# A change to a kernel

A Trainium2 kernel in Tile. Each change is traced through the code before it is run; then its result is given, and at the end why.

## The inputs

From the reference program:

~~~python
D_MODEL = 1024
BATCH = 1
SEQ = 256
DEPTH = 2
N_MIXERS = 2
N_SSM_LAYERS = (DEPTH + 1) // 2
N_ATTN_LAYERS = DEPTH // 2
SSM_WIDTH = D_MODEL
SSM_GROUP = 16
SSM_GROUPS = SSM_WIDTH // SSM_GROUP
SSM_STATE = 64
DT_MIN = 1e-3
DT_MAX = 1e-1
HEAD_DIM = 128
N_HEADS = D_MODEL // HEAD_DIM
ATTN_WIDTH = N_HEADS * HEAD_DIM
ROT_DIM = HEAD_DIM // 4
ROPE_THETA = 500000.0
MOBA_BLOCK = 256
MOBA_TOPK = 3
Q_CHUNK = 128
NORM_EPS = 1e-6
CHUNK = 64
SUB_CHUNK = 16
POOL_WIDTH = 512
POOL_GROUPS = 4
POOL_WINDOWS = (2, 4, 8, 16)
POOL_GROUP_DIM = POOL_WIDTH // POOL_GROUPS
HGRN_HEADS = 4
HGRN_EXPAND = 128
HGRN_HEAD_DIM = 128
HGRN_FORGET = HGRN_HEADS * HGRN_EXPAND
HGRN_INPUT = HGRN_HEADS * HGRN_HEAD_DIM
N_BRANCHES = 2
D_IN = POOL_WIDTH + 2 * HGRN_FORGET + 2 * HGRN_INPUT + N_BRANCHES * D_MODEL
D_FF = 2816
EPS = 1e-6
_drawn_inputs = setup_inputs
def setup_inputs(seed=0):
    out = dict(first_inputs(seed))
    for name, value in second_inputs(seed + 1).items():
        if name != "x":
            out[name + "_2"] = value
    return out
def setup_inputs(seed=0):
    import zlib
    import numpy as np
    out = dict(_drawn_inputs(seed))
    spreads = {}
    factors = {'norm_g': 5.89,
     'ssm_a_re': 8.0,
     'ssm_b_re': 3.524,
     'ssm_b_im': 3.595,
     'ssm_c_re': 3.57,
     'ssm_c_im': 3.528,
     'ssm_b_glu': 8.0,
     'attn_q_gain': 8.0,
     'attn_k_gain': 8.0,
     'lb_logits_2': 183.042,
     'hgrn_norm_2': 192.795,
     'ffn1_norm_2': 8.0,
     'ffn1_w_gate_2': 3.776,
     'ffn1_w_up_2': 3.54,
     'ffn1_w_down_2': 3.532,
     'mix_norm_2': 32.544,
     'pool_scale_2': 64.0,
     'ffn2_norm_2': 8.0,
     'ffn2_w_gate_2': 3.787,
     'ffn2_w_up_2': 3.546,
     'ffn2_w_down_2': 3.543}
    for name, (base, spread) in spreads.items():
        noise = np.random.default_rng([zlib.crc32(name.encode()), seed]).standard_normal(out[name].shape)
        drawn = base * np.exp(spread * noise) if base else spread * noise
        out[name] = __import__('jax').numpy.asarray(drawn.astype(out[name].dtype))
    for name, factor in factors.items():
        out[name] = (out[name] * factor).astype(out[name].dtype)
    return out
~~~

## The kernel

This version passes the check below. Parts that the changes do not touch are left out, as marked.

~~~python
# ... lines 1 to 4 stand in the diff
from concourse import mybir
F32 = mybir.dt.float32
F32R = mybir.dt.float32r
I32 = mybir.dt.int32
U8 = mybir.dt.uint8
AF = mybir.ActivationFunctionType
ALU = mybir.AluOpType
AX = mybir.AxisListType
PSUM = bass.MemoryType.PSUM
P = 128
T = 256
D = 1024
KC = D // P
EPS = 1e-6
NEG = -3.0e38
LARGE = -1.0e30
TAIL = 2
class Core:
    def __init__(self, tc, ctx):
        self.tc = tc
        self.nc = tc.nc
        self.const = ctx.enter_context(tc.tile_pool(name="const", bufs=1))
        self.wp = ctx.enter_context(tc.tile_pool(name="wp", bufs=4))
        self.ap = ctx.enter_context(tc.tile_pool(name="ap", bufs=1))
        self.ps = ctx.enter_context(tc.tile_pool(name="ps", bufs=4, space=PSUM))
        self.n = 0
# ... lines 31 to 36 stand in the diff
        return self.ap.tile(shape, dtype, tag="e", name=self.name(name), bufs=8)
    def f(self, shape, name, dtype=F32):
        return self.ap.tile(shape, dtype, tag="f", name=self.name(name), bufs=5)
    def big(self, shape, name, dtype=F32):
        return self.ap.tile(shape, dtype, tag="big", name=self.name(name), bufs=1)
    def s(self, shape, name, bufs=4):
        return self.ap.tile(shape, F32, tag="s", name=self.name(name), bufs=8)
    def psum(self, tag, shape, name):
        return self.ps.tile(shape, F32, tag=tag, name=self.name(name), bufs=4)
    def raw(self, src, kc, cols):
        raw = self.wp.tile([P, kc, cols], F32, tag="raw", name=self.name("raw"), bufs=3)
        self.nc.sync.dma_start(raw, src.rearrange("(c p) n -> p c n", p=P))
        return raw
    def slab(self, src, kc, cols):
        nc = self.nc
        raw = self.raw(src, kc, cols)
        hi = self.wp.tile([P, kc, cols], F32R, tag="whi", name=self.name("whi"))
        lo = self.wp.tile([P, kc, cols], F32R, tag="wlo", name=self.name("wlo"))
        nc.scalar.copy(hi, raw)
        nc.vector.tensor_tensor(lo, raw, hi.bitcast(F32), op=ALU.subtract)
# ... lines 57 to 63 left out
    def gemm(self, w, x, kc, col=0):
        acc = self.psum("ps", [P, 2, T], "g")
        for m in range(2):
            c0 = col + m * P
# ... lines 68 to 71 left out
    def gemm_tok(self, w, x, kc):
        acc = self.psum("ps", [P, 2, 256], "gt")
# ... lines 74 to 83 left out
        nc.scalar.activation(hi, x, AF.Copy, scale=g)
# ... lines 85 to 90 left out
        for _ in range(3):
# ... lines 92 to 95 left out
    def col_stats(self, sq, blocks, n):
        nc = self.nc
        st = self.psum("acc", [P, blocks, 2], "st")
# ... lines 99 to 103 left out
    def rows(self, col, blocks):
        ps = self.psum("acc", [P, blocks * P], "row")
        for b in range(blocks):
            self.nc.tensor.matmul(ps[:, b * P:(b + 1) * P], col[:, b:b + 1].broadcast_to([P, P]), self.ident,
                                  start=True, stop=True)
        return ps
    def squares(self, h):
        nc = self.nc
        a = self.f([P, 2, T], "sqa")
        nc.scalar.square(a, h[:, 0:2])
        for k in range(2, KC, 2):
            b = self.f([P, 2, T], "sqb")
            nc.scalar.square(b, h[:, k:k + 2])
            nc.vector.tensor_add(a, a, b)
        nc.vector.tensor_add(a[:, 0], a[:, 0], a[:, 1])
        return a[:, 0]
    def rstd(self, sq, half=False):
        col = self.col_stats(sq, 2, D)
        ps = self.rows(col, 2)
        r = self.ap.tile([P, T], F32, tag="rstd", name=self.name("rstd"), bufs=2)
        self.nc.vector.tensor_copy(r, ps)
        if half:
            r2 = self.ap.tile([P, T], F32, tag="rstd", name=self.name("rstd2"), bufs=2)
            self.nc.scalar.mul(r2, ps, 0.5)
            return col, r, r2
        return col, r
# ... lines 130 to 137 left out
def ffn(K, h, g, w_gate, w_up, w_down):
    nc = K.nc
    NP = w_gate.shape[1] // 256
    xg = K.normed(h, g)
    sq = K.squares(h)
    acc = [K.psum("acc", [P, 2, T], "acc") for _ in range(3)]
    hid = []
    R = None
    def down(j, mp, w, first, last):
        for m in range(2):
            for k in range(2):
                c0 = (2 * mp + m) * P
                K.mm3(acc[mp][:, m], [a[:, k, c0:c0 + P] for a in w], [hid[j][:, i, k] for i in range(2)],
                      first and m == 0 and k == 0, last and m == 1 and k == 1)
    for j in range(NP):
        wg = K.slab(w_gate[:, j * 256:(j + 1) * 256], KC, 256)
        pg = K.gemm(wg, xg, KC)
        if R is None:
            _, R, R05 = K.rstd(sq, True)
            acc.append(K.psum("acc", [P, 2, T], "acc"))
        wu = K.slab(w_up[:, j * 256:(j + 1) * 256], KC, 256)
        pu = K.gemm(wu, xg, KC)
        t = K.f([P, 2, T], "ft")
        nc.vector.tensor_tensor(t, pg, bc2(R), op=ALU.mult)
        nc.scalar.activation(t, t, AF.Silu)
# ... lines 163 to 165 left out
        hid.append(hh)
        if 1 <= j <= NP - TAIL:
            w = K.slab(w_down[(j - 1) * 256:j * 256, :], 2, D)
            for mp in range(4):
                down(j - 1, mp, w, j == 1, False)
    w = [K.slab(w_down[j * 256:(j + 1) * 256, :], 2, D) for j in range(NP - TAIL, NP)]
    for mp in range(4):
        for i, j in enumerate(range(NP - TAIL, NP)):
            down(j, mp, w[i], False, j == NP - 1)
        t = K.f([P, 2, T], "ft")
        nc.vector.tensor_tensor(t, acc[mp], bc2(R05), op=ALU.mult)
        nc.vector.tensor_add(h[:, 2 * mp:2 * mp + 2], h[:, 2 * mp:2 * mp + 2], t)
G = 64
NS = 64
CH = 16
# ... lines 181 to 421 stand in the diff
            for i in range(2):
# ... lines 423 to 459 stand in the diff
            for q in range(4):
                dst, src = y[32 * q:32 * q + 32, 2 * b:2 * b + 2, t], yy[32 * t:32 * t + 32, :, q]
                if t == q:
                    nc.scalar.copy(dst, src)
                elif (t + q) % 2:
# ... lines 465 to 478 stand in the diff
        acc = K.gemm(w, (yhi, ylo), KC)
        t = K.f([P, 2, T], "gl")
        for m in range(2):
            nc.scalar.activation(t[:, m], acc[:, m], AF.Sigmoid, bias=b_glu[:, 2 * s + m:2 * s + m + 1])
        ms = slice(2 * s, 2 * s + 2)
        V.tensor_tensor(t, t, yf[:, ms], op=ALU.mult)
        V.tensor_tensor(t, t, zf[:, ms], op=ALU.mult)
        K.split(ohi[:, ms], olo[:, ms], t)
    for s in range(4):
        w = K.slab(w_out[:, s * 256:(s + 1) * 256], KC, 256)
        acc = K.gemm(w, (ohi, olo), KC)
        for m in range(2):
            hv = h[:, 2 * s + m].rearrange("p (j t) -> p j t", t=L)
            V.tensor_tensor(hv, acc[:, m].rearrange("p (t j) -> p j t", t=L), hv, op=ALU.add)
H = 8
RH = 16
def rope_tables(K, cos_sin, gain, name):
    V = K.nc.vector
    gb = K.s([P, 2, RH], "gb")
    K.nc.gpsimd.dma_start(gb, gain[0:2 * RH].rearrange("(o a c) -> o a c", o=1, a=2).broadcast_to([P, 2, RH]))
    col = K.c([P, 1], name + "c")
    K.nc.gpsimd.dma_start(col, gain.rearrange("(p o) -> p o", o=1))
    V.memset(col[0:2 * RH], 1.0)
    tab = K.c([P, 2, 2, 2, RH], name + "t")
    for cs in range(2):
        for half in range(2):
            V.tensor_tensor(tab[:, cs, half], cos_sin[:, cs], gb[:, half][:, None, :].broadcast_to([P, 2, RH]), op=ALU.mult)
    return tab, col
def attention(K, h, g, w_in, q_rope, k_rope, w_out):
    nc = K.nc
    V = nc.vector
    xg = K.normed(h, g)
    sq = K.squares(h)
    qk = K.big([P, 2, 2, D], "qk")
# ... lines 513 to 515 left out
    v = K.e([P, 2, D], "v")
    z = K.e([P, H, T], "z")
    R = None
    for which, (dst, (tab, gcol)) in enumerate(((qT, q_rope), (kT, k_rope))):
        ss = K.s([P, 2, H], "ss")
        for s in range(4):
            w = K.slab(w_in[:, which * D + s * 256:which * D + (s + 1) * 256], KC, 256)
            acc = K.gemm_tok(w, xg, KC)
            if R is None:
                col, R = K.rstd(sq)
# ... lines 526 to 531 left out
        ms = K.s([P, 2 * H], "ms")
        V.tensor_scalar(ms, ss.rearrange("p t h -> p (t h)"), 1.0 / P, EPS, op0=ALU.mult, op1=ALU.add)
        rs = K.rsqrt(ms, 2 * H)
        x = qk[:, which]
        for tt in range(2):
# ... lines 537 to 543 left out
        V.tensor_tensor(m[0], x1, tb(0, 0), op=ALU.mult)
        V.tensor_tensor(m[1], x2, tb(1, 1), op=ALU.mult)
        V.tensor_tensor(m[2], x2, tb(0, 1), op=ALU.mult)
        V.tensor_tensor(m[3], x1, tb(1, 0), op=ALU.mult)
        V.tensor_tensor(x1, m[0], m[1], op=ALU.subtract)
        V.tensor_tensor(x2, m[2], m[3], op=ALU.add)
        for hh in range(0, H, 2):
            tp = K.psum("acc", [P, 2, 2, P], "tp")
# ... lines 552 to 557 left out
        acc = K.gemm_tok(w, xg, KC)
        for tt in range(2):
            nc.scalar.activation(v[:, tt, s * 256:(s + 1) * 256], acc[:, tt], AF.Copy, scale=col[:, tt:tt + 1])
    scale = float(P) ** -0.5
    pts = []
    for hd in range(H):
# ... lines 564 to 567 left out
        V.tensor_tensor(p, sp, causal, op=ALU.add)
# ... lines 569 to 578 left out
        tp = K.psum("acc", [P, 3 * P], "ptp")
        for i in range(3):
            nc.tensor.transpose(tp[:, i * P:(i + 1) * P], p[:, i * P:(i + 1) * P], K.ident)
        pt = K.f([P, 3 * P], "pt")
# ... lines 583 to 590 left out
    for s in range(4):
        w = K.slab(w_in[:, 3 * D + s * 256:3 * D + (s + 1) * 256], KC, 256)
        acc = K.gemm(w, xg, KC)
        zz = z[:, 2 * s:2 * s + 2]
        V.tensor_tensor(zz, acc, bc2(R), op=ALU.mult)
# ... lines 596 to 603 left out
        acc = K.gemm(w, (ohi, olo), KC)
# ... lines 605 to 608 left out
PAD = 16
def lower_bounds(K, logits):
    nc = K.nc
    V = nc.vector
# ... lines 613 to 628 left out
    V.tensor_scalar(omb, omb, 0.0, None, op0=ALU.max)
# ... lines 630 to 633 left out
        V.tensor_scalar(z, x, 0.0, LARGE, op0=ALU.is_le, op1=ALU.mult)
        V.tensor_add(out[:, i], t, z)
    return [None, out]
def hgrn_pair(K, hp, q, k, b, v, at):
    nc = K.nc
    V = nc.vector
# ... lines 640 to 642 left out
    def diag(pt, masks, lhs=None):
        ps = K.psum("acc", [P, 2, 2, P], "lv")
# ... lines 645 to 655 left out
    for n, s in enumerate((1, 2, 4, 8, 16, 32)):
        E = K.f([P, 2 * T], "E")
# ... lines 658 to 681 left out
    ps = diag(E, None)
    for i in range(2):
        nc.scalar.copy(atd[i][0:64, :, 64:P], ps[0:64, i, :, 64:P])
    ps = K.psum("acc", [P, 2, P], "cr")
# ... lines 686 to 694 left out
def hybrid(K, h, g, w_in, pool_w, pool_scale, lb, hgrn_norm, w_pool, w_hgrn, w_out):
    nc = K.nc
    V = nc.vector
    xg = K.normed(h, g)
    sq = K.squares(h)
    work = K.e([P, HH * 3 * P + 2 * T], "at")
    at = work[:, 0:HH * 3 * P].rearrange("p (h t) -> p h t", h=HH)
# ... lines 702 to 711 left out
    pw = K.f([P, 4, P], "pw")
    nc.gpsimd.dma_start(pw, pool_w.rearrange("g c d -> c g d"))
    R = None
    def proj(col):
        return K.gemm(K.slab(w_in[:, col:col + 256], KC, 256), xg, KC)
    for s in range(2):
        acc = proj(512 + 256 * s)
        if R is None:
            col, R = K.rstd(sq)
        qs = q[:, 2 * s:2 * s + 2]
        V.tensor_tensor(qs, acc, bc2(R), op=ALU.mult)
        nc.scalar.activation(qs, qs, AF.Silu)
    for s in range(2):
        acc = proj(1024 + 256 * s)
        sl = slice(2 * s, 2 * s + 2)
        z, l1 = K.f([P, 2, T], "fz"), K.f([P, 2, T], "l1")
        V.tensor_tensor(z, acc, bc2(R), op=ALU.mult)
        nc.scalar.activation(l1, z, AF.Abs)
        nc.scalar.activation(l1, l1, AF.Exp, scale=-1.0)
# ... lines 731 to 750 left out
        acc = K.gemm_tok(K.slab(w_in[:, 1536 + 256 * s:1792 + 256 * s], KC, 256), xg, KC)
        for tt in range(2):
# ... lines 753 to 755 left out
    for hp in range(2):
        o = hgrn_pair(K, hp, q, k, b, v, at)
        s2 = K.f([P, 2, T], "osq")
# ... lines 759 to 762 left out
        rs = K.col_stats(s2.rearrange("p i t -> p (i t)"), 4, P)
        rp = K.rows(rs, 4)
# ... lines 765 to 769 left out
        acc = proj(256 * s)
        V.tensor_tensor(u[:, 2 * s:2 * s + 2, PAD:], acc, bc2(R), op=ALU.mult)
    for s in range(2):
        acc = proj(2048 + 256 * s)
        V.tensor_tensor(og[:, 2 * s:2 * s + 2], acc, bc2(R), op=ALU.mult)
    gt = K.big([P, 2, KC, T], "gt")
    for s in range(8):
        acc = proj(2560 + 256 * s)
        V.tensor_tensor(gt[:, s // 4, 2 * (s % 4):2 * (s % 4) + 2], acc, bc2(R), op=ALU.mult)
    nc.scalar.activation(og, og, AF.Silu)
    for hp in range(2):
        sl = slice(2 * hp, 2 * hp + 2)
# ... lines 782 to 786 left out
    for i, w in enumerate(WINDOWS):
        nxt = K.e([P, 4, PAD + T], "ws")
        sh = w // 2
        n = PAD - w + 1
        V.tensor_add(nxt[:, i:, w - 1:], prev[:, i:, w - 1:], prev[:, i:, w - 1 - sh:PAD + T - sh])
        V.scalar_tensor_tensor(dd[:, i], nxt[:, i, PAD:], 1.0 / w, u[:, i, PAD:], op0=ALU.mult, op1=ALU.subtract)
        t = K.s([P, PAD], "pe")
        V.tensor_tensor(t, nxt[:, i, PAD:2 * PAD], K.inv[:, i], op=ALU.mult)
        V.tensor_tensor(dd[:, i, 0:PAD], t, u[:, i, PAD:2 * PAD], op=ALU.subtract)
        prev = nxt
    for i in range(0, 4, 2):
        pp = K.psum("acc", [P, 2, T], "pp")
        for j in range(2):
            nc.tensor.matmul(pp[:, j], pw[:, i + j], dd[:, i + j], start=True, stop=True)
# ... lines 801 to 805 left out
    for s in range(2):
        wa = K.slab(w_pool[:, s * 512:(s + 1) * 512], 4, 512)
        wb = K.slab(w_hgrn[:, s * 512:(s + 1) * 512], 4, 512)
        for i in range(2):
            pa = K.gemm(wa, [pl[:, j] for j in range(2)], 4, 256 * i)
            pb = K.gemm(wb, [hn[:, j] for j in range(2)], 4, 256 * i)
            sl = slice(4 * s + 2 * i, 4 * s + 2 * i + 2)
            V.tensor_tensor(gt[:, 0, sl], gt[:, 0, sl], pa, op=ALU.mult)
            V.tensor_tensor(gt[:, 1, sl], gt[:, 1, sl], pb, op=ALU.mult)
            V.tensor_add(gt[:, 0, sl], gt[:, 0, sl], gt[:, 1, sl])
            K.split(mhi[:, sl], mlo[:, sl], gt[:, 0, sl])
    for s in range(4):
        acc = K.gemm(K.slab(w_out[:, s * 256:(s + 1) * 256], KC, 256), (mhi, mlo), KC)
        sl = slice(2 * s, 2 * s + 2)
# ... lines 820 to 826 stand in the diff
    for k in range(0, KC, 2):
        tp = K.psum("acc", [P, 2, 2, P], "xp")
        for i in range(2):
            for tt in range(2):
                nc.tensor.transpose(tp[:, i, tt], xt[tt][:, (k + i) * P:(k + i + 1) * P], K.ident)
        nc.vector.tensor_copy(h[:, k:k + 2], tp.rearrange("p i t c -> p i (t c)"))
    return h
def store(K, h, g, out, norm=True):
    nc = K.nc
    if norm:
        sq = K.squares(h)
        col = K.col_stats(sq, 2, D)
        xg = K.e([P, KC, T], "xg")
        for k in range(KC):
            nc.scalar.activation(xg[:, k], h[:, k], AF.Copy, scale=g[:, k:k + 1])
    else:
        xg = h
        col = K.s([P, 2], "col")
        nc.vector.memset(col, 1.0)
    ot = [K.f([P, D], "ot") for _ in range(2)]
    for k in range(0, KC, 4):
        for tt in range(2):
            tp = K.psum("acc", [P, 4, P], "op")
            for i in range(4):
                nc.tensor.transpose(tp[:, i], xg[:, k + i, tt * P:(tt + 1) * P], K.ident)
            nc.vector.tensor_scalar(ot[tt][:, k * P:(k + 4) * P], tp.rearrange("p i c -> p (i c)"), col[:, tt:tt + 1],
                                    None, op0=ALU.mult)
            nc.sync.dma_start(out[tt * P:(tt + 1) * P, k * P:(k + 4) * P], ot[tt][:, k * P:(k + 4) * P])
def constants():
    p = np.arange(P)
    masks = np.zeros((P, 7, P), np.float32)
    masks[p, 0, p] = 1
    for n in range(6):
        s = 1 << n
        first = (p // s) % 2 == 0
        masks[:, n + 1] = first[:, None] & ~first[None, :] & (p[:, None] // (2 * s) == p[None, :] // (2 * s))
    causal = np.zeros((P, 3, P), np.float32)
    causal[:, 0] = causal[:, 2] = np.where(p[None, :] <= p[:, None], 0.0, NEG)
    half = 16
    freq = np.float32(500000.0) ** (-(np.arange(half, dtype=np.float32) * np.float32(2.0)) / np.float32(32))
    ang = np.arange(T, dtype=np.float32)[:, None] * freq.astype(np.float32)[None, :]
    rope = np.stack([np.cos(ang), np.sin(ang)]).astype(np.float32).reshape(2, 2, P, half).transpose(2, 0, 1, 3)
    inv = np.zeros((P, 4, PAD), np.float32)
    for i, w in enumerate(WINDOWS):
        inv[:, i] = 1.0 / np.minimum(np.arange(1, PAD + 1), w).astype(np.float32)
    eye32 = np.tile(np.eye(32, dtype=np.float32), (4, 1))
    return {"k_ident": np.eye(P, dtype=np.float32), "k_eye32": eye32, "k_masks": masks,
            "k_causal": causal.reshape(P, 3 * P), "k_rope": np.ascontiguousarray(rope), "k_inv": inv}
ROWS = {"ssm_b_glu": 8, "ffn1_norm_2": 16, "mix_norm_2": 16, "ffn2_norm_2": 16, "pool_scale_2": 8, "hgrn_norm_2": 8,
        "final_norm_2": 8}
def body(tc, I, out, ctx, only=None):
    K = Core(tc, ctx)
    nc = K.nc
# ... lines 880 to 895 stand in the diff
        rows = K.f([n, P], "rows")
        at = 0
        for name, m in ROWS.items():
            src = I[name].rearrange("l (m p) -> (l m) p", p=P) if len(I[name].shape) == 2 else I[name].rearrange("(m p) -> m p", p=P)
            nc.gpsimd.dma_start(rows[at:at + m], src)
            at += m
        ps = K.psum("acc", [P, n], "rows")
        nc.tensor.transpose(ps, rows, K.ident[:n, :n])
        cols = K.c([P, n], "cols")
        nc.vector.tensor_copy(cols, ps)
        at = 0
        for name, m in ROWS.items():
            col[name] = cols[:, at:at + m]
            at += m
        K.masks = K.c([P, 7, P], "masks", U8)
        mf = K.f([P, 7, P], "mf")
        K.rope = K.c([P, 2, 2, 16], "rope")
        K.inv = K.c([P, 4, PAD], "inv")
        for t, name in ((mf, "masks"), (K.rope, "rope"), (K.inv, "inv")):
            nc.gpsimd.dma_start(t, I["k_" + name])
        nc.gpsimd.tensor_copy(K.masks, mf)
        K.lbs = lower_bounds(K, I["lb_logits_2"])
        K.qr = rope_tables(K, K.rope, I["attn_q_gain"][0], "qr")
        K.kr = rope_tables(K, K.rope, I["attn_k_gain"][0], "kr")
    def at(name, l, n):
        return col[name][:, l * n:(l + 1) * n]
# ... lines 922 to 930 stand in the diff
    for l in range(2):
        if on(f"ffn1_{l}"):
            ffn(K, h, at("ffn1_norm_2", l, 8), I["ffn1_w_gate_2"][l], I["ffn1_w_up_2"][l], I["ffn1_w_down_2"][l])
        if on(f"mix_{l}"):
            hybrid(K, h, at("mix_norm_2", l, 8), I["w_in_2"][l], I["pool_w_2"][l], at("pool_scale_2", l, 4), K.lbs[l],
                   at("hgrn_norm_2", l, 4), I["w_pool_proj_2"][l], I["w_hgrn_proj_2"][l], I["w_out_2"][l])
        if on(f"ffn2_{l}"):
            ffn(K, h, at("ffn2_norm_2", l, 8), I["ffn2_w_gate_2"][l], I["ffn2_w_up_2"][l], I["ffn2_w_down_2"][l])
    store(K, h, col["final_norm_2"], out[0], only is None)
def kernel(**inputs):
    import concourse.bacc as bacc
    from concourse.bass_utils import run_bass_kernel_spmd
    nc = bacc.Bacc("TRN2", target_bir_lowering=False, num_devices=1)
    arrays = {k: np.ascontiguousarray(v) for k, v in inputs.items()}
    arrays.update(constants())
    arrays = {f"in_{k}_dram": v for k, v in arrays.items()}
    aps = {k[3:-5]: nc.dram_tensor(k, v.shape, mybir.dt.from_np(v.dtype), kind="ExternalInput").ap()
           for k, v in arrays.items()}
    out = nc.dram_tensor("out_0_dram", (1, T, D), F32, kind="ExternalOutput").ap()
    with tile.TileContext(nc) as tc, ExitStack() as ctx:
# ... lines 951 to 953 left out
~~~

## The check

Each version is built for the chip and then run in the instruction-level simulator with its race detector on. The run must end, and the outputs must be finite and agree with the reference within bounds. A version can fail by a data race, a semaphore race, a deadlock, NaN or inf, wrong values, a read of memory that it has not written, or a refusal by the build. The simulator fills memory that was never written with NaN and refuses most reads of bytes that still belong to an earlier tile. Tile gives a tile its slot at its first write; tiles of one tag take their slots in the order in which the code first writes them, while other ready work may be reordered; a deadlock over slots is found when the kernel is built. The race detector takes semaphore waits and drains, with what follows from them, as order. Queue order serves between TensorE's matmuls and transposes, except in the row-tile case below; on another engine it does not order a compute instruction's write after an earlier compute instruction's read, whatever the distance. It also counts as data races, when nothing orders them, two engines on one PSUM bank and 32-partition quadrant, reads included; two matmuls from different row tiles of one tiling mode into one bank and quadrant; and two Pool instructions in which different Q7 cores both read or both write the same 16 partitions, the cores being counted from each operand's start partition. A wait on an engine's compute instruction covers its earlier compute instructions. Most reads of SBUF or PSUM bytes last written under another tensor's name are refused, padding included.

## Change 1, to the kernel above

~~~diff
--- before.py
+++ after.py
@@ -1,4 +1,4 @@
-from contextlib import ExitStack
+from contextlib import ExitStack, contextmanager
 import numpy as np
 import concourse.bass as bass
 import concourse.tile as tile
@@ -31,6 +31,12 @@
     def name(self, s):
         self.n += 1
         return f"{s}_{self.n}"
+    @contextmanager
+    def after(self, *ins):
+        with ExitStack() as st:
+            for i in ins:
+                st.enter_context(self.tc.issue_after(i.ins))
+            yield
     def c(self, shape, name, dtype=F32):
         return self.const.tile(shape, dtype, tag=name, name=name)
     def e(self, shape, name, dtype=F32):
@@ -181,241 +187,291 @@
 L = 4
 J = T // L
 NPR = G // 2
-def ssm_params(K, a_re, a_im, log_dt):
-    nc = K.nc
-    prm = K.f([NPR, 3, P], "prm")
-    nc.scalar.dma_start(prm[:, 0], a_re.rearrange("(q g) p -> q (g p)", g=2))
-    nc.scalar.dma_start(prm[:, 1], a_im.rearrange("(q g) p -> q (g p)", g=2))
-    ldt = K.s([NPR, 2], "ldt")
-    nc.scalar.dma_start(ldt, log_dt.rearrange("(q g) -> q g", g=2))
-    return prm, ldt
-def ssm_tables(K, prm, ldt, raw, cin, dsk, bx):
+def ssm(K, x, g, w_in, a_re, a_im, log_dt, b_re, b_im, c_re, c_im, d_skip, w_glu, rest, b_glu, w_out):
     nc = K.nc
     V = nc.vector
+    ws = []
+    def load():
+        s = len(ws)
+        ws.append(K.raw(w_in[:, s * 256:(s + 1) * 256], KC, 256))
+    xt = [K.f([P, D], "xt") for _ in range(2)]
+    prm = K.f([NPR, 3, P], "prm")
+    ldt = K.s([NPR, 2], "ldt")
+    nc.scalar.dma_start(prm[:, 0], a_re.rearrange("(q g) p -> q (g p)", g=2))
+    nc.sync.dma_start(xt[0], x[0:P])
+    nc.scalar.dma_start(prm[:, 1], a_im.rearrange("(q g) p -> q (g p)", g=2))
+    nc.sync.dma_start(xt[1], x[P:T])
+    nc.scalar.dma_start(ldt, log_dt.rearrange("(q g) -> q g", g=2))
+    gcol = K.c([P, 2, KC], "norm_g")
+    nc.scalar.dma_start(gcol, g.rearrange("l (m p) -> p l m", p=P))
+    load()
+    raw = K.e([P, 2, 2, NPR, CH], "bc")
+    for i, b in enumerate((b_re, b_im)):
+        nc.sync.dma_start(raw[:, 0, i], b.rearrange("(q g) p c -> (g p) q c", g=2))
+    load()
+    cin = K.e([P, 2, KC, 2, NS], "cin")
+    for i, c in enumerate((c_re, c_im)):
+        nc.sync.dma_start(cin[:, i, :, 0], c.rearrange("(m g) c p -> (g c) m p", m=KC))
+    load()
+    dsk = K.s([P, KC], "dsk")
+    nc.gpsimd.dma_start(dsk, d_skip.rearrange("(m c) -> c m", c=P))
+    bx = [K.e([P, 2, 8, L, 2 * CH], "bx") for _ in range(4)]
     for i in range(4):
         nc.gpsimd.memset(bx[i], 0.0)
     nc.gpsimd.tensor_copy(cin[:, :, :, 1], cin[:, :, :, 0])
+    cx = K.e([P, 2, NPR, 2 * CH], "cx")
+    nc.gpsimd.memset(cx, 0.0)
+    cp = [[K.wp.tile([P, 16, L, 2 * CH], F32, tag="wlo", name=K.name("cp")) for _ in range(2)] for _ in range(2)]
+    for i in range(2):
+        for hf in range(2):
+            nc.gpsimd.memset(cp[i][hf], 0.0)
     V.tensor_copy(prm[:, 2].rearrange("q (g p) -> q g p", g=2), ldt[:, :, None].broadcast_to([NPR, 2, NS]))
     pt = K.psum("acc", [P, 3, NPR], "pt")
     for i in range(3):
         nc.tensor.transpose(pt[:, i], prm[:, i], K.ident[:NPR, :NPR])
+    h = K.h
+    for k in range(0, KC, 2):
+        tp = K.psum("acc" if k < 4 else "ps", [P, 2, 2, P], "xp")
+        for i in range(2):
+            for tt in range(2):
+                nc.tensor.transpose(tp[:, i, tt], xt[tt][:, (k + i) * P:(k + i + 1) * P], K.ident)
+        nc.scalar.copy(h[:, k:k + 2], tp.rearrange("p i t c -> p i (t c)"))
+    xg = K.e([P, KC, T], "xg")
+    for k in range(KC):
+        nc.scalar.activation(xg[:, k], h[:, k], AF.Copy, scale=gcol[:, 0, k:k + 1])
+    sq = []
+    for k in range(0, KC, 2):
+        sq.append(K.f([P, 2, T], "sq") if k < 4 else K.e([P, 2, T], "sq"))
+        nc.scalar.square(sq[-1], h[:, k:k + 2])
+    def proj(s):
+        w = ws[s]
+        acc = K.psum("ps", [P, 2, T], "g")
+        for m in range(2):
+            for k in range(KC):
+                nc.tensor.matmul(acc[:, m], w[:, k, m * P:(m + 1) * P], xg[:, k], start=k == 0, stop=k == KC - 1)
+        return acc
+    us = [proj(0)]
     pr = K.f([P, 24, NPR], "pr")
     n = [0]
     def new():
         n[0] += 1
         return pr[:, n[0] - 1]
     lr, li, dt = new(), new(), new()
-    V.tensor_copy(pr[:, 0:3], pt)
-    t0, t1, t2 = (new() for _ in range(3))
+    t0, t1, t2, mag, em, th, r, sn, cm = (new() for _ in range(9))
+    ar, ai, fr, fi, nr, den = (new() for _ in range(6))
     MAGIC = 12582912.0
-    def horner(out, x, coef):
-        V.tensor_scalar(out, x, coef[-1], None, op0=ALU.mult)
+    apow = [K.ap.tile([P, 4, NPR], F32, tag="apow", name=K.name("apow"), bufs=4) for _ in range(4)]
+    stat = []
+    def tt(out, a, b, op=ALU.mult):
+        V.tensor_tensor(out, a, b, op=op)
+    def ts(out, a, s1, s2, op0=ALU.mult, op1=ALU.add):
+        V.tensor_scalar(out, a, s1, s2, op0=op0, op1=op1)
+    def stt(out, a, s, b, op0=ALU.mult, op1=ALU.add):
+        V.scalar_tensor_tensor(out, a, s, b, op0=op0, op1=op1)
+    def horner(out, v, coef):
+        V.tensor_scalar(out, v, coef[-1], None, op0=ALU.mult)
         for c in coef[-2::-1]:
-            V.scalar_tensor_tensor(out, out, c, x, op0=ALU.add, op1=ALU.mult)
-    def expm1(x, two, em):
-        V.tensor_scalar(x, x, 88.0, -87.0, op0=ALU.min, op1=ALU.max)
-        V.tensor_scalar(t0, x, 1.4426950408889634, MAGIC, op0=ALU.mult, op1=ALU.add)
+            yield
+            stt(out, out, c, v, ALU.add, ALU.mult)
+    def expm1(v, two):
+        ts(v, v, 88.0, -87.0, ALU.min, ALU.max)
+        yield
+        ts(t0, v, 1.4426950408889634, MAGIC)
+        yield
         V.tensor_scalar(t0, t0, -MAGIC, None, op0=ALU.add)
-        V.scalar_tensor_tensor(t1, t0, -0.693359375, x, op0=ALU.mult, op1=ALU.add)
-        V.scalar_tensor_tensor(t1, t0, 2.12194440054690583e-4, t1, op0=ALU.mult, op1=ALU.add)
-        horner(em, t1, [1.0, 1 / 2, 1 / 6, 1 / 24, 1 / 120, 1 / 720, 1 / 5040, 1 / 40320])
-        V.tensor_scalar(two.bitcast(I32), t0, 127.0, 8388608.0, op0=ALU.add, op1=ALU.mult)
-    mag, em, th, r, sn, cm = (new() for _ in range(6))
-    expm1(dt, t2, em)
-    V.scalar_tensor_tensor(dt, em, 1.0, t2, op0=ALU.add, op1=ALU.mult)
-    V.tensor_tensor(mag, lr, dt, op=ALU.mult)
-    expm1(mag, t2, em)
-    V.scalar_tensor_tensor(mag, em, 1.0, t2, op0=ALU.add, op1=ALU.mult)
-    V.tensor_tensor(em, em, t2, op=ALU.mult)
-    V.scalar_tensor_tensor(em, t2, -1.0, em, op0=ALU.add, op1=ALU.add)
-    V.tensor_tensor(th, li, dt, op=ALU.mult)
-    V.tensor_scalar(t0, th, 0.15915494309189535, MAGIC, op0=ALU.mult, op1=ALU.add)
-    V.tensor_scalar(t0, t0, -MAGIC, None, op0=ALU.add)
-    V.scalar_tensor_tensor(r, t0, -6.28125, th, op0=ALU.mult, op1=ALU.add)
-    V.scalar_tensor_tensor(r, t0, -0.0019350051879882812, r, op0=ALU.mult, op1=ALU.add)
-    V.scalar_tensor_tensor(r, t0, -3.0199159819842837e-07, r, op0=ALU.mult, op1=ALU.add)
-    V.tensor_scalar(r, r, 0.5, None, op0=ALU.mult)
-    V.tensor_tensor(t0, r, r, op=ALU.mult)
-    fact = [float(np.prod(np.arange(1.0, n + 1))) for n in range(16)]
-    horner(t1, t0, [(-1.0) ** n / fact[2 * n + 1] for n in range(1, 7)])
-    V.scalar_tensor_tensor(sn, t1, 1.0, r, op0=ALU.add, op1=ALU.mult)
-    horner(t2, t0, [(-1.0) ** n / fact[2 * n] for n in range(1, 8)])
-    V.tensor_scalar(t2, t2, 1.0, 2.0, op0=ALU.add, op1=ALU.mult)
-    ar, ai = new(), new()
-    V.tensor_tensor(t1, t2, sn, op=ALU.mult)
-    V.tensor_tensor(ai, t1, mag, op=ALU.mult)
-    V.tensor_tensor(t1, sn, sn, op=ALU.mult)
-    V.scalar_tensor_tensor(cm, t1, -2.0, mag, op0=ALU.mult, op1=ALU.mult)
-    V.tensor_add(ar, mag, cm)
-    fr, fi, nr, den = (new() for _ in range(4))
-    V.tensor_add(nr, em, cm)
-    V.tensor_tensor(t0, lr, lr, op=ALU.mult)
-    V.tensor_tensor(t1, li, li, op=ALU.mult)
-    V.tensor_add(den, t0, t1)
-    V.reciprocal(den, den)
-    V.tensor_tensor(t0, nr, lr, op=ALU.mult)
-    V.tensor_tensor(t1, ai, li, op=ALU.mult)
-    V.tensor_add(t0, t0, t1)
-    V.tensor_tensor(fr, t0, den, op=ALU.mult)
-    V.tensor_tensor(t0, ai, lr, op=ALU.mult)
-    V.tensor_tensor(t1, nr, li, op=ALU.mult)
-    V.tensor_tensor(t0, t0, t1, op=ALU.subtract)
-    V.tensor_tensor(fi, t0, den, op=ALU.mult)
-    apow = []
-    wr, wi = ar, ai
-    for i in range(4):
-        pw = K.ap.tile([P, 4, NPR], F32, tag="apow", name=K.name("apow"), bufs=4)
-        nr_, ni_ = pw[:, 0], pw[:, 3]
-        V.tensor_tensor(t0, wr, wr, op=ALU.mult)
-        V.tensor_tensor(t1, wi, wi, op=ALU.mult)
-        V.tensor_tensor(ni_, wr, wi, op=ALU.mult)
-        V.tensor_tensor(nr_, t0, t1, op=ALU.subtract)
-        V.tensor_scalar(ni_, ni_, 2.0, None, op0=ALU.mult)
-        V.tensor_copy(pw[:, 1], nr_)
-        V.tensor_scalar(pw[:, 2], ni_, -1.0, None, op0=ALU.mult)
-        apow.append(pw)
-        wr, wi = nr_, ni_
-    def cmul(out, x, zr, zi):
+        yield
+        stt(t1, t0, -0.693359375, v)
+        yield
+        stt(t1, t0, 2.12194440054690583e-4, t1)
+        yield
+        yield from horner(em, t1, [1.0, 1 / 2, 1 / 6, 1 / 24, 1 / 120, 1 / 720, 1 / 5040, 1 / 40320])
+        ts(two.bitcast(I32), t0, 127.0, 8388608.0, ALU.add, ALU.mult)
+    def powers():
+        V.tensor_copy(pr[:, 0:3], pt)
+        yield
+        yield from expm1(dt, t2)
+        yield
+        stt(dt, em, 1.0, t2, ALU.add, ALU.mult)
+        yield
+        tt(mag, lr, dt)
+        tt(th, li, dt)
+        yield
+        yield from expm1(mag, t2)
+        yield
+        stt(mag, em, 1.0, t2, ALU.add, ALU.mult)
+        tt(em, em, t2)
+        ts(t0, th, 0.15915494309189535, MAGIC)
+        yield
+        stt(em, t2, -1.0, em, ALU.add, ALU.add)
+        V.tensor_scalar(t0, t0, -MAGIC, None, op0=ALU.add)
+        yield
+        stt(r, t0, -6.28125, th)
+        yield
+        stt(r, t0, -0.0019350051879882812, r)
+        yield
+        stt(r, t0, -3.0199159819842837e-07, r)
+        yield
+        V.tensor_scalar(r, r, 0.5, None, op0=ALU.mult)
+        yield
+        tt(t0, r, r)
+        yield
+        fact = [float(np.prod(np.arange(1.0, i + 1))) for i in range(16)]
+        for _ in zip(horner(t1, t0, [(-1.0) ** i / fact[2 * i + 1] for i in range(1, 7)]),
+                     horner(t2, t0, [(-1.0) ** i / fact[2 * i] for i in range(1, 7)])):
+            yield
+        yield
+        stt(sn, t1, 1.0, r, ALU.add, ALU.mult)
+        ts(t2, t2, 1.0, 2.0, ALU.add, ALU.mult)
+        yield
+        tt(t1, t2, sn)
+        tt(t2, sn, sn)
+        tt(den, lr, lr)
+        tt(ai, t1, mag)
+        stt(cm, t2, -2.0, mag, ALU.mult, ALU.mult)
+        tt(t0, li, li)
+        tt(ar, mag, cm, ALU.add)
+        tt(nr, em, cm, ALU.add)
+        tt(den, den, t0, ALU.add)
+        tt(t2, ai, li)
+        V.reciprocal(den, den)
+        tt(t1, nr, lr)
+        tt(t0, ai, lr)
+        tt(t1, t1, t2, ALU.add)
+        tt(t2, nr, li)
+        tt(fr, t1, den)
+        tt(t0, t0, t2, ALU.subtract)
+        yield
+        tt(fi, t0, den)
+    def squarings():
+        wr, wi = ar, ai
+        for i in range(4):
+            pw = apow[i]
+            tt(t0, wr, wr)
+            tt(t1, wi, wi)
+            tt(pw[:, 3], wr, wi)
+            tt(pw[:, 0], t0, t1, ALU.subtract)
+            V.tensor_scalar(pw[:, 3], pw[:, 3], 2.0, None, op0=ALU.mult)
+            V.tensor_copy(pw[:, 1], pw[:, 0])
+            V.tensor_scalar(pw[:, 2], pw[:, 3], -1.0, None, op0=ALU.mult)
+            wr, wi = pw[:, 0], pw[:, 3]
+    def norm():
+        V.tensor_add(sq[0], sq[0], sq[1])
+        yield
+        V.tensor_add(sq[2], sq[2], sq[3])
+        yield
+        V.tensor_add(sq[0], sq[0], sq[2])
+        yield
+        V.tensor_add(sq[0][:, 0], sq[0][:, 0], sq[0][:, 1])
+        yield
+        st = K.psum("acc", [P, 2, 2], "st")
+        for i in range(2):
+            nc.tensor.matmul(st[:, i], sq[0][:, 0, i * P:(i + 1) * P], K.ones[:, 0:2], start=True, stop=True)
+        ms = K.s([P, 2], "ms")
+        V.tensor_scalar(ms, st[:, :, 0], 1.0 / D, EPS, op0=ALU.mult, op1=ALU.add)
+        yield
+        y, a = K.s([P, 2], "rs"), K.s([P, 2], "ra")
+        V.tensor_scalar(y.bitcast(I32), ms.bitcast(I32), -0.5, 1597463007.0, op0=ALU.mult, op1=ALU.add)
+        yield
+        for _ in range(3):
+            tt(a, ms, y)
+            yield
+            stt(a, a, -0.5, y, ALU.mult, ALU.mult)
+            yield
+            stt(y, a, 1.5, y, ALU.add, ALU.mult)
+            yield
+        rp = K.rows(y, 2)
+        R = K.ap.tile([P, T], F32, tag="rstd", name=K.name("rstd"), bufs=2)
+        V.tensor_copy(R, rp)
+        stat.append(R)
+    pw = powers()
+    for _ in range(34):
+        next(pw)
+    nm = norm()
+    for _ in pw:
+        next(nm, None)
+    for _ in nm:
+        pass
+    R = stat[0]
+    for i in range(2):
+        for m0 in range(0, KC, 4):
+            ct = K.psum("acc", [P, 4, P], "ct")
+            for m in range(4):
+                nc.tensor.transpose(ct[:, m], cin[:, i, m0 + m], K.ident)
+            for gg in range(2):
+                s = slice(gg * NS, (gg + 1) * NS)
+                nc.scalar.copy(raw[s, 1, i, 4 * m0:4 * m0 + 16],
+                               ct[s].rearrange("p m (q g c) -> p (m q) g c", g=2, c=CH)[:, :, gg])
+    def cmul(out, v, zr, zi):
         m1, m2 = K.f([P, 2, NPR, CH], "m1"), K.f([P, 2, NPR, CH], "m2")
-        br, bi = (z[:, None, :, None].broadcast_to([P, 2, NPR, CH]) for z in (zr, zi))
-        V.tensor_tensor(m1, x, br, op=ALU.mult)
-        V.tensor_tensor(m2, x, bi, op=ALU.mult)
+        br, bi = (c[:, None, :, None].broadcast_to([P, 2, NPR, CH]) for c in (zr, zi))
+        V.tensor_tensor(m1, v, br, op=ALU.mult)
+        V.tensor_tensor(m2, v, bi, op=ALU.mult)
         V.tensor_tensor(out[:, 0], m1[:, 0], m2[:, 1], op=ALU.subtract)
         V.tensor_tensor(out[:, 1], m1[:, 1], m2[:, 0], op=ALU.add)
     bp = K.big([P, 2, L, NPR, CH], "bp")
     def spread(t):
         for i in range(2):
             for q8 in range(4):
-                for g in range(2):
-                    s = slice(g * NS, (g + 1) * NS)
-                    nc.scalar.copy(bx[q8][s, i, :, t, g * CH:(g + 1) * CH], bp[s, i, t, q8 * 8:q8 * 8 + 8])
+                for gg in range(2):
+                    s = slice(gg * NS, (gg + 1) * NS)
+                    nc.scalar.copy(bx[q8][s, i, :, t, gg * CH:(gg + 1) * CH], bp[s, i, t, q8 * 8:q8 * 8 + 8])
+    def perm(ap):
+        return ap.rearrange("p (j t) -> p t j", t=L)
+    u2 = K.e([P, KC, 4, J], "u2")
+    def evac_u(s):
+        u = K.f([P, 2, L, J], "u")
+        for m in range(2):
+            V.tensor_tensor(u[:, m], perm(us[s][:, m]), perm(R), op=ALU.mult)
+        for t in range(L):
+            for q in range(4):
+                src, dst = u[32 * q:32 * q + 32, :, t], u2[32 * t:32 * t + 32, 2 * s:2 * s + 2, q]
+                if t == q or s == 3 and (t + q) % 2:
+                    nc.scalar.copy(dst, src)
+                else:
+                    nc.sync.dma_start(dst, src)
     cmul(bp[:, :, 3], raw[:, 0], fr, fi)
+    squarings()
     spread(3)
-    for t in (2, 1, 0):
-        cmul(bp[:, :, t], bp[:, :, t + 1], ar, ai)
-        spread(t)
-    cx = K.e([P, 2, NPR, 2 * CH], "cx")
-    nc.gpsimd.memset(cx, 0.0)
-    for i in range(2):
-        for m0 in range(0, KC, 4):
-            ct = K.psum("acc", [P, 4, P], "ct")
-            for m in range(4):
-                nc.tensor.transpose(ct[:, m], cin[:, i, m0 + m], K.ident)
-            for g in range(2):
-                s = slice(g * NS, (g + 1) * NS)
-                nc.scalar.copy(raw[s, 1, i, 4 * m0:4 * m0 + 16],
-                               ct[s].rearrange("p m (q g c) -> p (m q) g c", g=2, c=CH)[:, :, g])
-    for i in range(2):
-        for g in range(2):
-            s = slice(g * NS, (g + 1) * NS)
-            nc.scalar.mul(cx[s, i, :, g * CH:(g + 1) * CH], raw[s, 1, i], 1.0 - 2.0 * i)
+    evac_u(0)
+    load()
+    us.append(proj(1))
+    cmul(bp[:, :, 2], bp[:, :, 3], ar, ai)
+    spread(2)
+    us.append(proj(2))
+    evac_u(1)
+    load()
+    cmul(bp[:, :, 1], bp[:, :, 2], ar, ai)
+    spread(1)
+    us.append(proj(3))
+    evac_u(2)
+    load()
+    cmul(bp[:, :, 0], bp[:, :, 1], ar, ai)
+    spread(0)
     vt = [[K.wp.tile([P, 16, P], F32, tag="whi", name=K.name("vt")) for _ in range(2)] for _ in range(2)]
     for m in range(KC):
+        if m == 2:
+            evac_u(3)
+            load()
         for i in range(2):
             vp = K.psum("acc", [P, 4, P], "vp")
             for q in range(4):
                 nc.tensor.transpose(vp[:, q], bx[m // 2][:, i, 4 * (m % 2) + q].rearrange("p t c -> p (t c)"), K.ident)
             nc.scalar.copy(vt[i][m // 4][:, 4 * (m % 4):4 * (m % 4) + 4], vp)
-    def within():
-        ks = []
-        for hf in range(2):
-            kps = K.psum("acc", [P, 4, L, 2 * CH], "kps")
-            for m in range(4 * hf, 4 * hf + 4):
-                for q in range(4):
-                    for i in range(2):
-                        nc.tensor.matmul(kps[32 * q:32 * q + 32, m % 4], cx[:, i, 4 * m + q], bx[m // 2][:, i, 4 * (m % 2) + q],
-                                         start=i == 0, stop=i == 1)
-            k = K.f([P, 4, 7, 2 * CH], "ks")
-            nc.gpsimd.memset(k[:, :, 4:7], 0.0)
-            nc.scalar.copy(k[:, :, 0:3], kps[:, :, 0:3])
-            for m in range(4):
-                V.scalar_tensor_tensor(k[:, m, 3], K.eye32, dsk[:, 4 * hf + m:4 * hf + m + 1], kps[:, m, 3],
-                                       op0=ALU.mult, op1=ALU.add)
-            ks.append(k)
-        tz = [K.e([P, 4, 4, L, 2 * CH], "tz") for _ in range(2)]
-        for m in range(KC):
-            tp = K.psum("acc", [P, L, P], "tp")
-            kf = ks[m // 4][:, m % 4].rearrange("p a c -> p (a c)")
-            for t in range(L):
-                nc.tensor.transpose(tp[:, t], kf[:, 32 * (3 - t):32 * (3 - t) + P], K.ident)
-            nc.scalar.copy(tz[m // 4][:, m % 4].rearrange("p q t c -> p t q c"), tp.rearrange("p t (q c) -> p t q c", q=4))
-        return tz
-    def read_out():
-        cp = [[K.wp.tile([P, 16, L, 2 * CH], F32, tag="wlo", name=K.name("cp")) for _ in range(2)] for _ in range(2)]
-        for i in range(2):
-            for h in range(2):
-                nc.gpsimd.memset(cp[i][h], 0.0)
-        cur, nxt = raw[:, 1], raw[:, 0]
-        for t in range(L):
-            cmul(nxt, cur, ar, ai)
-            for i in range(2):
-                for h in range(2):
-                    for g in range(2):
-                        s = slice(g * NS, (g + 1) * NS)
-                        nc.scalar.mul(cp[i][h][s, :, t, g * CH:(g + 1) * CH], nxt[s, i, h * 16:h * 16 + 16], 1.0 - 2.0 * i)
-            cur, nxt = nxt, cur
-        return cp
-    return apow, vt, within, read_out
-def ssm(K, h, g, w_in, prm, b_re, b_im, c_re, c_im, d_skip, w_glu, rest, b_glu, w_out):
-    nc = K.nc
-    V = nc.vector
-    ws = []
-    def load(n):
-        for _ in range(n):
-            s = len(ws)
-            ws.append(K.raw(w_in[:, s * 256:(s + 1) * 256], KC, 256))
-    load(1)
-    raw = K.e([P, 2, 2, NPR, CH], "bc")
-    for i, b in enumerate((b_re, b_im)):
-        nc.sync.dma_start(raw[:, 0, i], b.rearrange("(q g) p c -> (g p) q c", g=2))
-    load(1)
-    cin = K.e([P, 2, KC, 2, NS], "cin")
-    for i, c in enumerate((c_re, c_im)):
-        nc.sync.dma_start(cin[:, i, :, 0], c.rearrange("(m g) c p -> (g c) m p", m=KC))
-    dsk = K.s([P, KC], "dsk")
-    nc.gpsimd.dma_start(dsk, d_skip.rearrange("(m c) -> c m", c=P))
-    load(1)
-    xg = K.e([P, KC, T], "xg")
-    for k in range(KC):
-        nc.scalar.activation(xg[:, k], h[:, k], AF.Copy, scale=g[:, k:k + 1])
-    _, R = K.rstd(K.squares(h))
-    bx = [K.e([P, 2, 8, L, 2 * CH], "bx") for _ in range(4)]
-    apow, vt, within, read_out = ssm_tables(K, *prm, raw, cin, dsk, bx)
-    u2 = K.e([P, KC, 4, J], "u2")
-    def perm(ap):
-        return ap.rearrange("p (j t) -> p t j", t=L)
-    def proj(s):
-        if s >= len(ws):
-            load(1)
-        w = ws[s]
-        acc = K.psum("ps", [P, 2, T], "g")
-        for m in range(2):
-            for k in range(KC):
-                nc.tensor.matmul(acc[:, m], w[:, k, m * P:(m + 1) * P], xg[:, k], start=k == 0, stop=k == KC - 1)
-        return acc
-    for s in range(4):
-        acc = proj(s)
-        u = K.f([P, 2, L, J], "u")
-        for m in range(2):
-            V.tensor_tensor(u[:, m], perm(acc[:, m]), perm(R), op=ALU.mult)
-        for t in range(L):
-            for q in range(4):
-                src, dst = u[32 * q:32 * q + 32, :, t], u2[32 * t:32 * t + 32, 2 * s:2 * s + 2, q]
-                if t == q:
-                    nc.scalar.copy(dst, src)
-                else:
-                    nc.sync.dma_start(dst, src)
-    cp = read_out()
+    for i in range(2):
+        for gg in range(2):
+            s = slice(gg * NS, (gg + 1) * NS)
+            nc.scalar.mul(cx[s, i, :, gg * CH:(gg + 1) * CH], raw[s, 1, i], 1.0 - 2.0 * i)
     S = K.big([P, J + 1, 2, NPR], "S")
     nc.gpsimd.memset(S[:, 0], 0.0)
-    def step(out, a, x, v):
-        n, w = x.shape[1], x.shape[3]
+    def step(out, a, v, add):
+        n, w = v.shape[1], v.shape[3]
         m1, m2 = (K.f([P, n, 2, w], "m") if n > 1 else K.s([P, n, 2, w], "m") for _ in range(2))
         br, bi = (c[:, None, :, :].broadcast_to([P, n, 2, w]) for c in (a[:, 0:2], a[:, 2:4]))
-        V.tensor_tensor(m1, x, br, op=ALU.mult)
-        V.tensor_tensor(m2, x[:, :, ::-1], bi, op=ALU.mult)
-        V.tensor_add(m1, m1, v)
+        V.tensor_tensor(m1, v, br, op=ALU.mult)
+        V.tensor_tensor(m2, v[:, :, ::-1], bi, op=ALU.mult)
+        V.tensor_add(m1, m1, add)
         V.tensor_add(out, m1, m2)
+    cur, nxt = raw[:, 1], raw[:, 0]
     for m in range(KC):
         vps = K.psum("acc", [P, 4, 2, J], "vps")
         for q in range(4):
@@ -423,37 +479,64 @@
                 nc.tensor.matmul(vps[:, q, i], vt[i][m // 4][:, 4 * (m % 4) + q], u2[:, m, q], start=True, stop=True)
         for i in range(2):
             nc.scalar.copy(S[:, 1:, i, 4 * m:4 * m + 4].rearrange("p j q -> p q j"), vps[:, :, i])
-        if m % 2:
+        if m % 2 == 0:
+            t = m // 2
+            cmul(nxt, cur, ar, ai)
+            for i in range(2):
+                for hf in range(2):
+                    for gg in range(2):
+                        s = slice(gg * NS, (gg + 1) * NS)
+                        nc.scalar.mul(cp[i][hf][s, :, t, gg * CH:(gg + 1) * CH], nxt[s, i, hf * 16:hf * 16 + 16],
+                                      1.0 - 2.0 * i)
+            cur, nxt = nxt, cur
+        else:
             ps = slice(4 * m - 4, 4 * m + 4)
             a4, a8 = apow[1][:, :, ps], apow[2][:, :, ps]
             step(S[:, 2::2, :, ps], a4, S[:, 1::2, :, ps], S[:, 2::2, :, ps])
             step(S[:, 4::4, :, ps], a8, S[:, 2::4, :, ps], S[:, 4::4, :, ps])
+    ks = []
+    for hf in range(2):
+        kps = K.psum("acc", [P, 4, L, 2 * CH], "kps")
+        for m in range(4 * hf, 4 * hf + 4):
+            for q in range(4):
+                for i in range(2):
+                    nc.tensor.matmul(kps[32 * q:32 * q + 32, m % 4], cx[:, i, 4 * m + q], bx[m // 2][:, i, 4 * (m % 2) + q],
+                                     start=i == 0, stop=i == 1)
+        k = K.f([P, 4, 7, 2 * CH], "ks")
+        nc.gpsimd.memset(k[:, :, 4:7], 0.0)
+        nc.scalar.copy(k[:, :, 0:3], kps[:, :, 0:3])
+        for m in range(4):
+            V.scalar_tensor_tensor(k[:, m, 3], K.eye32, dsk[:, 4 * hf + m:4 * hf + m + 1], kps[:, m, 3],
+                                   op0=ALU.mult, op1=ALU.add)
+        ks.append(k)
     for j in range(0, J, 4):
         step(S[:, j + 4:j + 5], apow[3], S[:, j:j + 1], S[:, j + 4:j + 5])
-    tz = within()
-    z = K.e([P, KC, L, J], "z")
+    tz = [K.e([P, 4, 4, L, 2 * CH], "tz") for _ in range(2)]
+    for m in range(KC):
+        tp = K.psum("acc", [P, L, P], "tp")
+        kf = ks[m // 4][:, m % 4].rearrange("p a c -> p (a c)")
+        for t in range(L):
+            nc.tensor.transpose(tp[:, t], kf[:, 32 * (3 - t):32 * (3 - t) + P], K.ident)
+        nc.scalar.copy(tz[m // 4][:, m % 4].rearrange("p q t c -> p t q c"), tp.rearrange("p t (q c) -> p t q c", q=4))
     yps = [K.psum("acc", [P, 8, J], "yps") for _ in range(4)]
     for b in range(4):
         for q in range(8):
             m = 2 * b + q // 4
             nc.tensor.matmul(yps[b][:, q], tz[m // 4][:, m % 4, q % 4], u2[:, m, q % 4], start=q == 0, stop=False)
-    for s in range(4, 8):
-        acc = proj(s)
-        for m in range(2):
-            zz = z[:, 2 * (s - 4) + m]
-            V.tensor_tensor(zz, perm(acc[:, m]), perm(R), op=ALU.mult)
-    nc.scalar.activation(z, z, AF.Silu)
     y = K.e([P, KC, L, J], "y")
-    for b in range(4):
+    z = K.e([P, KC, L, J], "z")
+    def post(b):
         ps = slice(8 * b, 8 * b + 8)
         a4, a8 = apow[1][:, :, ps], apow[2][:, :, ps]
         step(S[:, 2:J:4, :, ps], a8, S[:, 0:J:4, :, ps], S[:, 2:J:4, :, ps])
         step(S[:, 1:J:2, :, ps], a4, S[:, 0:J:2, :, ps], S[:, 1:J:2, :, ps])
+    def read(b):
         for q in range(8):
             for i in range(2):
                 pr = 8 * b + q
                 nc.tensor.matmul(yps[b][:, q], cp[i][pr // 16][:, pr % 16], S[:, 0:J, i, pr],
                                  start=False, stop=q == 7 and i == 1)
+    def leave(b):
         yy = K.f([P, 2, 4, J], "yy")
         nc.scalar.activation(yy, yps[b].rearrange("p (m q) j -> p m q j", m=2), AF.Gelu_apprx_tanh)
         for t in range(L):
@@ -465,14 +548,37 @@
                     V.tensor_copy(dst, src)
                 else:
                     nc.sync.dma_start(dst, src)
-    rest()
-    b_glu = b_glu()
-    yhi, ylo = K.e([P, KC, T], "yhi", F32R), K.e([P, KC, T], "ylo", F32R)
-    yf = y.rearrange("p m t j -> p m (t j)")
-    for b in range(4):
+    def parts(b):
         s = slice(2 * b, 2 * b + 2)
         K.split(yhi[:, s], ylo[:, s], yf[:, s])
+    yf = y.rearrange("p m t j -> p m (t j)")
     zf = z.rearrange("p m t j -> p m (t j)")
+    yhi, ylo = K.e([P, KC, T], "yhi", F32R), K.e([P, KC, T], "ylo", F32R)
+    gacc = {4: proj(4)}
+    post(0)
+    post(1)
+    read(0)
+    leave(0)
+    read(1)
+    leave(1)
+    post(2)
+    parts(0)
+    read(2)
+    leave(2)
+    post(3)
+    parts(1)
+    read(3)
+    leave(3)
+    parts(2)
+    load()
+    for s in range(4, 8):
+        acc = gacc[4] if s == 4 else proj(s)
+        for m in range(2):
+            V.tensor_tensor(z[:, 2 * (s - 4) + m], perm(acc[:, m]), perm(R), op=ALU.mult)
+    parts(3)
+    nc.scalar.activation(z, z, AF.Silu)
+    yield gcol
+    b_glu = b_glu()
     ohi, olo = K.e([P, KC, T], "ohi", F32R), K.e([P, KC, T], "olo", F32R)
     for s in range(4):
         w = K.slab(w_glu[:, s * 256:(s + 1) * 256], KC, 256)
@@ -820,7 +926,7 @@
         V.tensor_tensor(h[:, sl], acc, h[:, sl], op=ALU.add)
 def load_x(K, x):
     nc = K.nc
-    h = K.c([P, KC, T], "h")
+    h = K.h
     xt = [K.f([P, D], "xt") for _ in range(2)]
     for tt in range(2):
         nc.sync.dma_start(xt[tt], x[tt * P:(tt + 1) * P])
@@ -880,16 +986,11 @@
     K.causal = I["k_causal"]
     K.ident = K.c([P, P], "ident")
     nc.sync.dma_start(K.ident, I["k_ident"])
-    params = None
-    if only in (None, "ssm"):
-        params = ssm_params(K, I["ssm_a_re"][0], I["ssm_a_im"][0], I["ssm_log_dt"][0])
-    h = load_x(K, I["x"][0])
-    norm_g = K.c([P, 2, KC], "norm_g")
-    nc.scalar.dma_start(norm_g, I["norm_g"].rearrange("l (m p) -> p l m", p=P))
+    K.h = h = K.c([P, KC, T], "h")
+    K.ones = K.c([P, 2], "ones")
+    nc.vector.memset(K.ones, 1.0)
     K.eye32 = K.c([P, 32], "eye32")
     nc.gpsimd.dma_start(K.eye32, I["k_eye32"])
-    K.ones = K.c([P, 2], "ones")
-    nc.vector.memset(K.ones, 1.0)
     col = {}
     def rest():
         n = sum(ROWS.values())
@@ -922,9 +1023,18 @@
     def on(name):
         return only is None or only == name
     if on("ssm"):
-        ssm(K, h, norm_g[:, 0], I["ssm_w_in"][0], params, I["ssm_b_re"][0], I["ssm_b_im"][0], I["ssm_c_re"][0],
-            I["ssm_c_im"][0], I["ssm_d"][0], I["ssm_w_glu"][0], rest, lambda: col["ssm_b_glu"], I["ssm_w_out"][0])
+        first = ssm(K, I["x"][0], I["norm_g"], *[I["ssm_" + k][0] for k in
+                    ("w_in", "a_re", "a_im", "log_dt", "b_re", "b_im", "c_re", "c_im", "d", "w_glu")], rest,
+                    lambda: col["ssm_b_glu"], I["ssm_w_out"][0])
+        with tc.manual_schedule():
+            norm_g = next(first)
+            rest()
+        for _ in first:
+            pass
     else:
+        load_x(K, I["x"][0])
+        norm_g = K.c([P, 2, KC], "norm_g")
+        nc.scalar.dma_start(norm_g, I["norm_g"].rearrange("l (m p) -> p l m", p=P))
         rest()
     if on("attn"):
         attention(K, h, norm_g[:, 1], I["attn_w_in"][0], K.qr, K.kr, I["attn_w_out"][0])
~~~

### Trace

1. Diff in order.
 - Import of `contextmanager`.
 - `Core.after`: new method; no printed line calls it.
 - `ssm_params`, `ssm_tables` and `ssm` become one generator `ssm`. It loads x itself, builds tables, normalises and projects. Tags touched, those of the `const` pool apart: `f` (5), `e` (8), `s` (8), `raw` (3), `whi`/`wlo` (4), `apow` (4), `rstd` (2), `big` (1), PSUM `acc` (4) and `ps` (4).
 - The parameter chain becomes the generators `powers()`, `horner` and `expm1`, interleaved by `next` with `norm()`, another generator.
 - `evac_u`, `proj`, `cmul`, `spread` are interleaved; the `cp` fills move into the vps loop; kps/ks/tz are placed inline; `post/read/leave/parts` are pipelined.
 - `load_x` uses `K.h`; `body` sets `K.h`, `K.ones`, `K.eye32` and runs the generator to its `yield`, then `rest()`, under `tc.manual_schedule()`.

2. PSUM size. A tile `[P, 2, T]` F32 is 2*256*4 = 2048 bytes, one bank. Tags `acc` and `ps` have 4 slots each, 8 banks in all, which the Trainium skill's PSUM page gives as the whole of a partition. The first tiles of `acc` in code order are: `pt`, `xp` for k=0, `xp` for k=2, `st`, `row`, `ct`. In `ps`: `xp` for k=4 and 6, then `g` of `proj(0)`. All within count at this point; `pt` leaves with the first `V.tensor_copy(pr[:, 0:3], pt)`.

3. `K.h` and `K.ones`. `K.h = h = K.c(...)` and the `K.ones` memset stand before `ssm` runs. `h` is written pair by pair by `nc.scalar.copy(h[:, k:k + 2], ...)`, k = 0, 2, 4, 6, before `xg` reads it. Closed by those copies.

4. Tag `f`, 5 slots. First writes: `prm`, `xt[0]`, `xt[1]`, `sq[0]`, `sq[1]` make 5. `pr`, the sixth, is first written in `powers()`. `prm` is last read by the three `nc.tensor.transpose(pt[:, i], prm[:, i], ...)`, which come earlier, so a slot frees. `xt` is last read by the xp transposes, also earlier. No suspicion remains at this place.

5. Does `pr` have enough columns? 3 + 9 + 6 = 18 calls of `new()` against 24. It fits.

6. Does `next(pw)` 34 times run past the end? Yields: 1 after the copy, 12 in the first `expm1` (5 plus 7 from eight coefficients) and one after it, 14. After `dt` 15, after `mag`/`th` 16, second `expm1` 28, after it 29. Then 30 and 31, the three `r` lines 34, the halving 35, `r*r` 36, the zip loop 41, then 42, 43 and 44. So 34 of 44 is legal; 10 remain to interleave with `norm()`, and `for _ in nm` finishes it.

7. The zip loop. `for _ in zip(horner(t1, ...), horner(t2, ...))`: both have six coefficients, hence five yields each, with a sixth `next` needed to issue the last `stt`. On the sixth round zip advances the first, which issues its last `stt` and ends; zip then stops without advancing the second. Is the final `stt` of `t2`, with coefficient -1/2, issued? No line advances that generator again. So `t2` holds v/24 - v²/720 + ... in place of -v/2 + v²/24 - ..., and `ts(t2, t2, 1.0, 2.0, ALU.add, ALU.mult)` makes 2(1 + v/24 ...) instead of 2cos(r). At r = 1 that is about 2.08 against 1.08. `ai`, then `fr`, `fi`, every power and the tables built from them follow. Wrong, if the program gets that far.

8. Tag `e`, 8 slots, from `tag="e", name=self.name(name), bufs=8`. First writes in code order:
 1 `raw` ("bc"), by DMA of b.
 2 `cin`, by DMA of c.
 3 to 6 `bx[0..3]`, by `nc.gpsimd.memset(bx[i], 0.0)`.
 7 `cx`, by memset.
 8 `xg`, by `nc.scalar.activation(xg[:, k], ...)`.
 9 and 10: `sq.append(K.f([P, 2, T], "sq") if k < 4 else K.e([P, 2, T], "sq"))`, k = 4 and k = 6, by `nc.scalar.square(sq[-1], ...)`.
 Two tiles more than slots, so one of the first eight has to be done before `sq[2]` is written, and another before `sq[3]`.

9. Which of the eight can be done by then? Last reads:
 - `raw`: `cmul(bp[:, :, 3], raw[:, 0], fr, fi)` and the four `cmul(nxt, cur, ar, ai)`, all after `norm()`.
 - `cin`: `nc.tensor.transpose(ct[:, m], cin[:, i, m0 + m], K.ident)`, after `R = stat[0]`.
 - `bx`: the `vp` transposes and the `kps` matmuls, later.
 - `cx`: the `kps` matmuls, later.
 - `xg`: `proj(7)`, near the yield.
 None has its last read before the squares in code order.

10. Could `cin`, the earliest to end, be read out early? Its transposes need only `cin` and an `acc` slot. But `ct` is the tile after `st` and `row` in tag `acc`, and tiles of one tag are first written in code order. `st` is first written by `nc.tensor.matmul(st[:, i], sq[0][:, 0, ...], K.ones[:, 0:2], ...)`, which reads `sq[0]` after `V.tensor_add(sq[2], sq[2], sq[3])` and `V.tensor_add(sq[0], sq[0], sq[2])`. So `st` needs `sq[2]` and `sq[3]` written. Under `manual_schedule` the TensorE program order says the same: `st`, then `row`, then `ct`.

11. The cycle: the square into `sq[2]` waits for an `e` slot; the earliest possible release is `cin`; its release waits for the `ct` transposes; those stand behind `st`; `st` waits for the square into `sq[2]`. No DMA or other engine can break it, since the other seven tiles also have reads that need `fr`, `ar` or `R` from behind the same point. Even with `cin` gone, `sq[3]` would need a second slot, and the next candidates live further on.

12. Does the earlier code carry the same load? There `squares` drew its buffers from tag `f`, and before `cin` was consumed tag `e` held `raw`, `cin`, `xg`, four `bx` and `cx`: exactly 8. `u2`, the ninth, was written after the `ct` transposes. The two extra `e` squares and their place before `ct` are new.

13. Remaining places, briefly. `raw` tag: three loads go in before `proj(0)`, and the fourth `load()` follows `proj(0)`, so slots turn over. `wlo`: four `cp` tiles fill four slots; `whi`: four `vt`; `K.slab` follows after the yield, when both are spent. `Core.after` has no caller. The left-out lines of the helpers do not bear on the slot count.

14. Weighing. Two faults follow from printed lines. The lost `stt` of step 7 would give wrong values, but only in a kernel that is built. The slot cycle of steps 8 to 11 holds on every schedule and is met while the kernel is built. The forecast is a deadlock over the slots of tag `e`.

Verdict before the run: it deadlocks (chance of passing: 3 in 100).

### Result

The version deadlocked.

~~~text
DeadlockException: Deadlock detected!
Tile sq_28_162 (needed by I-163, InstActivation from kernel.py::245) is waiting for a slot of tag 'e' of pool 'ap' (bufs=8); all of that tag's slots are held by bc_6_89, bx_11_101, bx_12_102, bx_13_103, bx_14_104, cin_8_94, cx_15_110, xg_25_149.
If the tiles on a line above must be live at the same time, raise bufs= for their tag or give some of them another tag.
  line 1060, in kernel: with tile.TileContext(nc) as tc, ExitStack() as ctx:
~~~

## Trying a fix

Steps 8 to 11 found it: `sq_28_162` is the k = 4 square, the ninth claimant of tag `e` (bufs=8), behind `bc`, four `bx`, `cin`, `cx` and `xg`. Tag `f` can take it and k = 6. Step 7's lost `stt` is mended too.

~~~diff
--- before.py
+++ after.py
@@ -242,5 +242,5 @@
     sq = []
     for k in range(0, KC, 2):
-        sq.append(K.f([P, 2, T], "sq") if k < 4 else K.e([P, 2, T], "sq"))
+        sq.append(K.f([P, 2, T], "sq"))
         nc.scalar.square(sq[-1], h[:, k:k + 2])
     def proj(s):
@@ -317,7 +317,8 @@
         yield
         fact = [float(np.prod(np.arange(1.0, i + 1))) for i in range(16)]
-        for _ in zip(horner(t1, t0, [(-1.0) ** i / fact[2 * i + 1] for i in range(1, 7)]),
-                     horner(t2, t0, [(-1.0) ** i / fact[2 * i] for i in range(1, 7)])):
+        cosine = horner(t2, t0, [(-1.0) ** i / fact[2 * i] for i in range(1, 7)])
+        for _ in zip(horner(t1, t0, [(-1.0) ** i / fact[2 * i + 1] for i in range(1, 7)]), cosine):
             yield
+        next(cosine, None)
         yield
         stt(sn, t1, 1.0, r, ALU.add, ALU.mult)
~~~

In tag `f`, the squares for k = 4 and 6 and then `pr` replace `prm`, `xt[0]` and `xt[1]`, whose last reads are earlier transposes. Four squares and `pr` then fill its five slots until `norm()` frees squares for `cmul`. Tag `e` holds eight until `cin` makes room for `u2`. The final `next` completes the cosine without changing the yield count. The long fixed order, unreached by the failed build, remains the risk. Chance of passing: 77 in 100.

The patched version passed the check.

The run confirms that the slot cycle and any later fault that fails the check are gone; the patched version was not run on a chip. The patch cures the slot fault. It gives up the freedom to write `pr` once `prm` is free: `pr` is now the eighth `f` tile and also waits for the `xt` transposes. Neither hunk was run alone, so the need for `next(cosine, None)` rests on the code.

## Why change 1 failed

The deciding rule is in the check's text: a tile takes its slot at its first write, and tiles of one tag are first written in code order. A ninth tile of an eight-slot tag therefore needs one holder whose last read or write does not wait for that tile, whether through data, through the order of another tag or otherwise. The reads of `cin` use no square's data; they wait because `ct` stands behind `st` in tag `acc`, and `st` needs the squares.

Before the change, `squares` drew its buffers from tag `f`, and the ninth `e` tile was `u2`, written after the `ct` transposes had released `cin`.

On a chip. The build stops while the instructions are being ordered, so no program exists and nothing reaches a chip.

The trace in hindsight. Steps 8 to 11 decided it.

Step 9 is false on `raw`: "Last reads" names the `cmul` calls, but the last is `nc.scalar.mul(cp[i][hf]..., nxt[...])` at t = 3. The finding does not depend on it.

Step 11's reason for the other seven is loose. `fr` and `ar` come from `powers()`, which reads no square, so only the code order puts them behind that point. The last reads of `raw`, `bx` and `cx` wait for data from `ct`; those of `xg` wait for `ps` slots that `evac_u` frees with `R`. The conclusion stands.

Recounted and right: 18 of 24 columns, 44 yields, 34 taken, 2.08 against 1.08.

Step 7's lost `stt` is real by the code, but its effect was not run, since the first build stopped and the patched version advances that `horner` to its end.

Step 10's sentence on `manual_schedule` is not needed; the `acc` tag order carries the step without it. Step 13's closing sentence rests on left-out helper lines.

To carry over. When a change moves a buffer to another pool tag, list that tag's tiles in order of first write and check, for each tile beyond `bufs`, that the last read or write of one more holder can run before that tile is written, following the order of the other tags, PSUM's included, and any fixed engine order as well.
